# A change to a kernel

A Trainium2 kernel in Tile for eight cores. Each change is traced through the code before it is run; then its result is given, and at the end why.

## The inputs

From the reference program:

~~~python
D_MODEL = 1024
BATCH = 1
SEQ = 256
DEPTH = 2
N_A_LAYERS = DEPTH // 2
N_B_LAYERS = DEPTH - N_A_LAYERS
NORM_EPS = 1e-6
MEM_LEN = 256
MEM_HEADS = 4
MEM_HEAD_DIM = D_MODEL // 8
MEM_WIDTH = MEM_HEADS * MEM_HEAD_DIM
SSD_HEAD_DIM = 64
SSD_INNER = 3 * D_MODEL // 2
SSD_HEADS = SSD_INNER // SSD_HEAD_DIM
SSD_GROUPS = 4
SSD_STATE = 128
CONV_WIDTH = 4
SSD_CHUNK = 128
DT_MIN = 1e-3
DT_MAX = 1e-1
CONV_CH = SSD_INNER + 2 * SSD_GROUPS * SSD_STATE
A_IN_WIDTH = SSD_INNER + CONV_CH + SSD_HEADS + MEM_WIDTH
A_MIX_WIDTH = SSD_INNER + MEM_WIDTH
HEAD_DIM = 64
Q_HEADS = D_MODEL // HEAD_DIM
KV_HEADS = 4
WINDOW = 128
ATTN_BLOCK = 128
ROT_DIM = HEAD_DIM // 4
ROPE_THETA = 500000.0
Q_WIDTH = Q_HEADS * HEAD_DIM
KV_WIDTH = KV_HEADS * HEAD_DIM
B_MIX_WIDTH = Q_WIDTH + MEM_WIDTH
N_EXPERT_GROUPS = 4
EXPERTS_PER_GROUP = 8
N_EXPERTS = N_EXPERT_GROUPS * EXPERTS_PER_GROUP
TOP_K_IN_GROUP = 2
D_EXPERT = D_MODEL // 2
kernel_name = 'yoco_ssd_swa_sink_memory_hmoe'
~~~

The reference program's inputs, by name, type and shape, before any split over the cores:

~~~text
x: bfloat16 [1, 256, 1024]
mem: bfloat16 [1, 256, 1024]
a_norm_w: bfloat16 [1, 1024]
a_in_w: bfloat16 [1, 1024, 4632]
a_conv_w: bfloat16 [1, 4, 2560]
a_conv_b: bfloat16 [1, 2560]
a_dt_bias: bfloat16 [1, 24]
a_a_log: bfloat16 [1, 24]
a_d_skip: bfloat16 [1, 24]
a_gnorm_w: bfloat16 [1, 1536]
a_out_w: bfloat16 [1, 2048, 1024]
kv_norm_w: bfloat16 [1024]
w_kv: bfloat16 [1024, 512]
b_norm_w: bfloat16 [1, 1024]
b_in_w: bfloat16 [1, 1024, 1536]
b_sinks: bfloat16 [1, 16]
b_out_w: bfloat16 [1, 1536, 1024]
mem_norm_w: bfloat16 [2, 1024]
mem_w_kv: bfloat16 [2, 1024, 1024]
ffn_norm_w: bfloat16 [2, 1024]
router_group_w: bfloat16 [2, 1024, 4]
router_group_b: bfloat16 [2, 4]
router_expert_w: bfloat16 [2, 1024, 32]
router_expert_b: bfloat16 [2, 32]
w_gate: bfloat16 [2, 32, 1024, 512]
w_up: bfloat16 [2, 32, 1024, 512]
w_down: bfloat16 [2, 32, 512, 1024]
final_norm_w: bfloat16 [1024]
~~~

## The kernel

This version passes the check below.

~~~python
import math
from contextlib import ExitStack, contextmanager
import ml_dtypes
import numpy as np
import concourse.bass as bass
from concourse import mybir
BF = mybir.dt.bfloat16
F32 = mybir.dt.float32
F16 = mybir.dt.float16
I32 = mybir.dt.int32
ACT = mybir.ActivationFunctionType
ALU = mybir.AluOpType
AX = mybir.AxisListType
GROUPS = [list(range(8))]
EPS = 1e-6
CAP = 64
NEG = -30000.0
P = 128
def input_shard_spec():
    e8 = (None, ("core_a", "core_b", "hbm"), None, None)
    return {"w_gate": e8, "w_up": e8, "w_down": e8}
def _consts16():
    u = np.arange(P)[:, None]
    c = np.arange(P)[None, :]
    key = (u // 64) * 16 + u % 16
    n16, n80 = np.arange(16)[None, :], np.arange(80)[None, :]
    parts = {
        "ident": (u == c),
        "tri": (u <= c),
        "b16": (n16 == u % 16),
        "b80": (n80 == 64 * ((u // 16) % 2) + (u % 16)),
        "iota": np.broadcast_to(np.arange(1, CAP + 1)[None, :], (P, CAP)),
        "bsum": (key == key.T),
        "bsel": (key == np.arange(32)[None, :]),
        "perm": (c % 64 < 16) & (u // 64 == c // 64) & (u % 64 == (c % 64 + 8) % 16),
    }
    off, arrs, n = {}, [], 0
    for k, a in parts.items():
        off[k] = (n, a.shape[1])
        n += a.shape[1]
        arrs.append(a.astype(np.float32))
    return off, np.concatenate(arrs, 1).astype(np.float16)
def _half_consts():
    i = np.arange(8, dtype=np.float64)
    inv = 500000.0 ** (-2.0 * i / 16)
    outs_f, outs_m = [], []
    for half in range(2):
        def tab(base):
            pos = base + np.arange(P)
            ang = inv[:, None] * pos[None, :]
            cs = np.ones((64, P))
            sn = np.zeros((64, P))
            cs[0:8], cs[8:16] = np.cos(ang), np.cos(ang)
            sn[0:8], sn[8:16] = -np.sin(ang), np.sin(ang)
            return np.concatenate([cs, cs]), np.concatenate([sn, sn])
        (c0, s0), (c1, s1), (cq, sq) = tab(0), tab(P), tab(P * half)
        outs_f.append(np.concatenate([c0, c1, cq, s0, s1, sq], 1))
        t = np.arange(P)[:, None]
        s = np.arange(P)[None, :]
        causal = np.where(s <= t, 0.0, 8 * NEG)
        shut = np.full((P, P), 8 * NEG)
        outs_m.append(np.concatenate([np.where(s > t, 0.0, 8 * NEG), causal] if half else [causal, shut], 1))
    return (np.stack(outs_f).astype(np.float16),
            np.stack(outs_m).astype(np.float32).astype(ml_dtypes.bfloat16))
def kernel(tc, ins, outs):
    with ExitStack() as es:
        _body(tc, ins, outs[0], es)
def _body(tc, ins, out, es):
    nc = tc.nc
    pe, ve, ac, gp, sp = nc.tensor, nc.vector, nc.scalar, nc.gpsimd, nc.sync
    es.enter_context(nc.allow_low_precision(reason="half-precision activations"))
    cst = es.enter_context(tc.sbuf_pool(name="cst", bufs=1))
    wt = es.enter_context(tc.sbuf_pool(name="wt", bufs=1))
    ps = es.enter_context(tc.psum_pool(name="ps", bufs=1))
    wk = [None]
    pid_s = sp.partition_id()
    g_s = sp.snap(pid_s // 2)
    h_s = sp.snap(pid_s % 2)
    pid_g = gp.partition_id()
    g_g = gp.snap(pid_g // 2)
    h_g = gp.snap(pid_g % 2)
    uid = [0]
    def sb(shape, dt=F16, pool=None, tag=None, bufs=1):
        uid[0] += 1
        return (pool or wk[0]).tile(shape, dt, name=f"t{uid[0]}", tag=tag or f"t{uid[0]}", bufs=bufs)
    def psm(shape, dt=F32):
        uid[0] += 1
        return ps.tile(shape, dt, name=f"p{uid[0]}", tag="sm", bufs=4)
    def psb(shape, dt=F32):
        uid[0] += 1
        return ps.tile(shape, dt, name=f"p{uid[0]}", tag="hb", bufs=4)
    es.enter_context(tc.manual_schedule())
    phase_n = [0]
    @contextmanager
    def phase():
        phase_n[0] += 1
        with tc.sbuf_pool(name=f"ph{phase_n[0]}", bufs=1, reuse_waits="tile") as p:
            wk[0] = p
            yield
        wk[0] = None
    ph = ExitStack()
    ph.enter_context(phase())
    def next_phase():
        ph.close()
        ph.enter_context(phase())
    rx = {"rv": sb([P, 1024], pool=cst), "XT": sb([P, 8, 2, P], pool=cst), "ye": sb([P, 2, 4, 256], BF, pool=cst),
          "xe": sb([P, 2, 4, 256], pool=cst), "gt": sb([P, 2, 5], F32, pool=cst), "ry": sb([P, 2, 1024], pool=cst)}
    keys = ["rv0", "rv1", "XT", "ye"] + [f"{k}{l}" for k in ("xe", "gt", "ry") for l in range(2)]
    cc = es.enter_context(tc.collective(replica_groups=GROUPS, shared_outs=[t[:] for t in rx.values()], sems=len(keys)))
    rsem = dict(zip(keys, cc.sems))
    for key in keys:
        rx.setdefault(key, rx.get(key[:2]))
    rinc = {}
    def send(key, dst, src, **kw):
        rinc[key] = sum(cc.remote_dma_broadcast_einops(d, s, remote_sem=rsem[key], **kw) for d, s in zip(dst, src))
    def recv(key):
        cc.wait_inc(rsem[key], rinc[key], acquire=[rx[key][:]])
        return rx[key]
    coff, carr = _consts16()
    farr, marr = _half_consts()
    c16_d = nc.inline_tensor(carr, name="c16_tab")
    cf_d = nc.inline_tensor(farr, name="cf_tab")
    cm_d = nc.inline_tensor(marr, name="cm_tab")
    hi_d = nc.inline_tensor(np.array([[0], [1]], np.int32), name="hi_tab")
    hf_d = nc.inline_tensor(np.stack([np.zeros((P, 1)), np.ones((P, 1))]).astype(np.float32), name="hf_tab")
    SYNC = mybir.DependencyInfo(mybir.DependencyClass.Sync, mybir.DependencyReason.DATA)
    stream = []
    hold = [None]
    def ld(dst, src, depth=2):
        d = sp.dma_start(out=dst, in_=src)
        if len(stream) >= depth:
            tc.add_manual_dep(d.ins, stream[-depth].ins.name, SYNC, reason="bounded load queue")
        if hold[0] is not None:
            tc.add_manual_dep(d.ins, hold[0].ins.name, SYNC, reason="exchange goes first")
            hold[0] = None
        stream.append(d)
    def gate(inst):
        hold[0] = inst
    x2d = ins["x"][0]
    a_in = ins["a_in_w"][0]
    xm = sb([P, 1024], BF)
    xp = sb([P, 1024], BF)
    cc16 = sb([P, carr.shape[1]], pool=cst)
    vrA = sb([32, P], BF)
    vrB = sb([48, P], BF)
    cw = ins["a_conv_w"][0]
    cbias = ins["a_conv_b"]
    hit = sb([1, 1], I32, pool=cst)
    gp.dma_start(out=hit[:], in_=hi_d[bass.ds(h_g, 1), :])
    hft = sb([P, 1], F32, pool=cst)
    gp.dma_start(out=hft[:], in_=hf_d[bass.ds(h_g, 1), :, :].rearrange("a p c -> (a p) c"))
    ve.memset(vrA[:], 0.0)
    sp.dma_start(out=xm[:], in_=x2d[bass.ds(h_s * 128, 128), :])
    ac.dma_start(out=vrA[0:8, :], in_=ins["a_norm_w"][0].rearrange("(k p) -> k p", p=P))
    ac.dma_start(out=cc16[:, 0:256], in_=c16_d[:, 0:256])
    ac.dma_start(out=xp[:], in_=x2d[0:128, :])
    ac.dma_start(out=cc16[:, 256:], in_=c16_d[:, 256:])
    cwt = sb([4, 640], BF)
    sp.dma_start(out=cwt[:, 0:384], in_=cw[:, bass.ds(g_s * 384, 384)])
    gp.dma_start(out=cwt[:, 384:512], in_=cw[:, bass.ds(g_g * 128 + 1536, 128)])
    gp.dma_start(out=cwt[:, 512:640], in_=cw[:, bass.ds(g_g * 128 + 2048, 128)])
    gp.dma_start(out=vrA[8:11, :], in_=ins["a_gnorm_w"][0, bass.ds(g_g * 384, 384)].rearrange("(b p) -> b p", p=P))
    def kp(src):
        return src.rearrange("(k p) c -> p k c", p=P)
    def wcol(src, n, width, key):
        t = sb([P, n, width], BF, pool=wt, tag=key)
        ld(t[:], kp(src))
        return t
    w_dt = wcol(a_in[:, bass.ds(g_s * 6 + 4096, 6)], 8, 6, "w_dt")
    w_x = wcol(a_in[:, bass.ds(g_s * 384 + 1536, 384)], 8, 384, "w_x")
    w_bc = sb([P, 8, 256], BF, pool=wt, tag="w_bc")
    ld(w_bc[:, :, 0:128], kp(a_in[:, bass.ds(g_s * 128 + 3072, 128)]))
    ld(w_bc[:, :, 128:256], kp(a_in[:, bass.ds(g_s * 128 + 3584, 128)]))
    def bcast(src_row, n, np_=P):
        t = sb([np_, n], BF, pool=cst)
        gp.dma_start(out=t[:], in_=src_row.partition_broadcast(np_))
        return t
    dtb = bcast(ins["a_dt_bias"][0, bass.ds(g_g * 6, 6)], 6)
    alog = bcast(ins["a_a_log"][0, bass.ds(g_g * 6, 6)], 6)
    cbx = sb([1, 640], BF, pool=cst)
    gp.dma_start(out=cbx[:, 0:384], in_=cbias[:, bass.ds(g_g * 384, 384)])
    gp.dma_start(out=cbx[:, 384:512], in_=cbias[:, bass.ds(g_g * 128 + 1536, 128)])
    gp.dma_start(out=cbx[:, 512:640], in_=cbias[:, bass.ds(g_g * 128 + 2048, 128)])
    nhalf = sb([P, 2], F32, pool=cst)
    gp.memset(nhalf[:], -0.5)
    U = [sb([P, 259]) for _ in range(5)]
    for b in range(4):
        gp.memset(U[b][:, 0:3], 0.0)
    mem_t = [sb([P, 1024], BF, pool=cst) for i in range(2)]
    for i in range(2):
        ld(mem_t[i][:], ins["mem"][0, 128 * i:128 * i + 128, :])
    def memw_load(l):
        t = sb([P, 8, 256], BF, pool=wt, tag="memw")
        src = ins["mem_w_kv"][l]
        ld(t[:, :, 0:128], kp(src[:, bass.ds(g_s * 128, 128)]))
        ld(t[:, :, 128:256], kp(src[:, bass.ds(g_s * 128 + 512, 128)]))
        return t
    memw = [memw_load(0)]
    w_qm = wcol(a_in[:, bass.ds(g_s * 128 + 4120, 128)], 8, 128, "w_qm")
    w_z = wcol(a_in[:, bass.ds(g_s * 384, 384)], 8, 384, "w_z")
    a_out = ins["a_out_w"][0]
    w_oy = sb([P, 3, 1024], BF, pool=wt, tag="w_oy")
    ld(w_oy[:], a_out[bass.ds(g_s * 384, 384), :].rearrange("(b p) c -> p b c", p=P))
    w_om = sb([P, 1024], BF, pool=wt, tag="w_om")
    ld(w_om[:], a_out[bass.ds(g_s * 128 + 1536, 128), :])
    rw, rb = [], []
    def router_load(l):
        t = sb([P, 8, 36], BF, pool=cst)
        sp.dma_start(out=t[:, :, 0:4], in_=kp(ins["router_group_w"][l]))
        sp.dma_start(out=t[:, :, 4:36], in_=kp(ins["router_expert_w"][l]))
        rw.append(t)
    router_load(0)
    NW = 9
    moew = [[{}, {}], [{}, {}]]
    def expert_loads(l):
        for pair in range(2):
            for nm, src in (("g", ins["w_gate"]), ("u", ins["w_up"]), ("d", ins["w_down"])):
                for e in (2 * pair, 2 * pair + 1):
                    shape = [P, 4, 1024] if nm == "d" else [P, 8, 512]
                    late = nm == "d" and pair == 1
                    if late:
                        t = wk[0].tile(shape, BF, name=f"we{l}{nm}{e}", tag=f"we{e}", bufs=1)
                    else:
                        t = wt.tile(shape, BF, name=f"we{l}{nm}{e}", tag="we", bufs=NW)
                    ld(t[:], src[l, e].rearrange("(k p) f -> p k f", p=P))
                    moew[l][pair][nm, e] = t
                    yield
    eq = [expert_loads(0), expert_loads(1)]
    def load_next(l, n):
        for _ in range(n):
            next(eq[l], None)
    load_next(0, 4)
    bw = {}
    def load_b1():
        bw["q"] = wcol(ins["b_in_w"][0][:, bass.ds(g_s * 256, 256)], 8, 256, "w_z")
        bw["x"] = sb([P, 8, 256], BF, pool=wt, tag="w_bc")
        for o, src, n in ((0, ins["b_in_w"][0][:, bass.ds(g_s * 128 + 1024, 128)], 128),
                          (128, ins["w_kv"][:, bass.ds(g_s * 64, 64)], 64), (192, ins["w_kv"][:, bass.ds(g_s * 64 + 256, 64)], 64)):
            ld(bw["x"][:, :, o:o + n], kp(src))
        memw.append(memw_load(1))
    cf = sb([P, 768], pool=cst)
    swm = sb([P, 256], BF, pool=cst)
    flw = sb([P, 256], BF, pool=cst)
    def load_b2():
        ld(cf[:], cf_d[bass.ds(h_s, 1), :, :].rearrange("a p c -> (a p) c"))
        bw["m"] = sb([P, 1024], BF, pool=wt, tag="w_om")
        ld(bw["m"][:], ins["b_out_w"][0][bass.ds(g_s * 128 + 1024, 128), :])
        bw["a"] = sb([P, 2, 1024], BF, pool=wt, tag="w_qm2")
        ld(bw["a"][:], ins["b_out_w"][0][bass.ds(g_s * 256, 256), :].rearrange("(b p) c -> p b c", p=P))
        sp.dma_start(out=swm[:], in_=cm_d[bass.ds(h_s, 1), :, :].rearrange("a p c -> (a p) c"))
        router_load(1)
        for j in range(2):
            for q in range(4):
                sp.dma_start(out=flw[64 * j + 16 * q:64 * j + 16 * q + 16, :],
                             in_=ins["final_norm_w"][256 * q:256 * q + 256].partition_broadcast(16))
    VA = {"an": 0, "gw": 8}
    VB = {"mn": 0, "bn": 16, "kn": 24, "fn": 32}
    def C(name):
        o, n = coff[name]
        return cc16[:, o:o + n]
    ident, tri = C("ident"), cc16[:, coff["tri"][0]:coff["tri"][0] + 128]
    ones = sb([P, P], pool=cst)
    wband = sb([P, 256], pool=cst)
    w2 = sb([P, 256], pool=cst)
    wz = sb([P, 512], pool=cst)
    ve.memset(wz[:], 0.0)
    ve.memset(ones[:], 1.0)
    ones = ones[:]
    def warm(n):
        if n:
            t = psb([P, 512])
            for i in range(n):
                pe.matmul(t[:], wz[:, 0:128], wz[:], start=True, stop=True)
    def rstd_of(ss, n, pool=None):
        np_, w = ss.shape[0], ss.shape[1]
        ms = sb([np_, w], F32)
        ve.tensor_scalar(ms[:], ss, 1.0 / n, EPS, ALU.mult, ALU.add)
        r = sb([np_, w], F32, pool=pool)
        gp.tensor_tensor(r[:], ms[:], nhalf[0:np_, 0:w], op=ALU.pow)
        return r
    def actdummy(func):
        t = sb([1, 2], F32, pool=cst, tag="adum")
        ac.activation(t[:], wz[0:1, 0:2], func)
    warm(11)
    actdummy(ACT.Softplus)
    idb = sb([P, P], BF, pool=cst)
    ve.tensor_copy(idb[:], ident)
    ss2 = sb([P, 2], F32)
    junk = sb([P, 1024], tag="mxs", bufs=1)
    ac.activation(junk[:], xm[:], ACT.Square, accum_out=ss2[:, 1:2])
    vpsA = psm([P, 52], BF)
    pe.transpose(vpsA[:, 0:32], vrA[:], idb[0:32, 0:32])
    for b in range(5):
        pe.transpose(vpsA[:, 32 + 4 * b:36 + 4 * b], cwt[:, 128 * b:128 * b + 128], idb[0:4, 0:4])
    vA = sb([P, 52], F32, pool=cst)
    ve.tensor_copy(vA[:], vpsA[:])
    junk2 = sb([P, 1024], tag="mxs", bufs=1)
    ve.scalar_tensor_tensor(junk2[:], xp[:], 1.0, xp[:], ALU.mult, ALU.mult, accum_out=ss2[:, 0:1])
    stri = sb([P, P], pool=cst)
    neg = sb([P, P], pool=cst)
    slt = sb([P, P], pool=cst)
    bsum = sb([P, 160], F32, pool=cst)
    def derive():
        gp.tensor_copy(wband[:, 128:144], C("b16"))
        gp.tensor_copy(w2[:, 128:208], C("b80"))
        gp.tensor_tensor(slt[:], tri, ident, op=ALU.subtract)
        o = coff["bsum"][0]
        gp.tensor_copy(bsum[:], cc16[:, o:o + 160])
    xT = sb([P, 8, 256])
    r2 = rstd_of(ss2[:], 1024)
    gp.dma_start(out=vrB[0:16, :], in_=ins["mem_norm_w"].rearrange("l (k p) -> (l k) p", p=P))
    gp.dma_start(out=vrB[16:24, :], in_=ins["b_norm_w"][0].rearrange("(k p) -> k p", p=P))
    gp.dma_start(out=vrB[24:32, :], in_=ins["kv_norm_w"].rearrange("(k p) -> k p", p=P))
    gp.dma_start(out=vrB[32:48, :], in_=ins["ffn_norm_w"].rearrange("l (k p) -> (l k) p", p=P))
    gp.tensor_scalar(stri[:], tri, 0.5, None, ALU.is_lt)
    gp.tensor_scalar(neg[:], tri, 0.5, NEG, ALU.is_lt, ALU.mult)
    r_m, r_p = r2[:, 1:2], r2[:, 0:1]
    for hh in range(2):
        for t, src in ((1, xm), (0, xp)):
            tp = psm([P, 4, P], BF)
            for k in range(4):
                kk = hh * 4 + k
                pe.transpose(tp[:, k, :], src[:, 128 * kk:128 * kk + 128], idb[:])
            dst = xT[:, 4 * hh:4 * hh + 4, 128 * t:128 * t + 128]
            if t == 1:
                ve.tensor_tensor(dst, tp[:], vA[:, 4 * hh:4 * hh + 4].unsqueeze(2).to_broadcast([P, 4, P]), op=ALU.mult)
            else:
                for k in range(4):
                    ac.activation(dst[:, k, :], tp[:, k, :], ACT.Copy, scale=vA[:, 4 * hh + k:4 * hh + k + 1])
        warm(1 + hh)
    dgr = sb([P, 2, P])
    ve.tensor_scalar(dgr[:, 0, :], ident, r_p, hft[:], ALU.mult, ALU.mult)
    ve.tensor_scalar(dgr[:, 1, :], ident, r_m, None, ALU.mult)
    diag = sb([P, 5, 4, P])
    def mkdiag(b):
        if b >= 3:
            gp.tensor_tensor(diag[:, b], ident.unsqueeze(1).to_broadcast([P, 4, P]),
                             vA[:, 32 + 4 * b:36 + 4 * b].unsqueeze(2).to_broadcast([P, 4, P]), op=ALU.mult)
            return
        for j in range(4):
            c = 32 + 4 * b + j
            ve.tensor_scalar(diag[:, b, j, :], ident, vA[:, c:c + 1], None, ALU.mult)
    mkdiag(3)
    mkdiag(4)
    dps = psm([P, 2, 6])
    for t in (1, 0):
        for k in range(8):
            pe.matmul(dps[:, t, :], xT[:, k, 128 * t:128 * t + 128], w_dt[:, k, :], start=(k == 0), stop=(k == 7))
    rps = psm([P, 256])
    pe.matmul(rps[:], ones, dgr[:].rearrange("p t c -> p (t c)"), start=True, stop=True)
    rbc = sb([P, 256], F32)
    ac.copy(rbc[:], rps[:])
    dtx = sb([P, 2, 6], F32)
    for t in range(2):
        ve.scalar_tensor_tensor(dtx[:, t, :], dps[:, t, :], r2[:, t:t + 1], dtb[:], ALU.mult, ALU.add)
    dt = sb([P, 2, 6], F32)
    ac.activation(dt[:], dtx[:], ACT.Softplus)
    av = sb([P, 6], F32)
    ac.activation(av[:], alog[:], ACT.Exp)
    mkdiag(0)
    def proj(b):
        if b < 4:
            pp = psm([P, 256])
            for k in range(8):
                lhs = w_x[:, k, 128 * b:128 * b + 128] if b < 3 else w_bc[:, k, 0:128]
                pe.matmul(pp[:], lhs, xT[:, k, :], start=(k == 0), stop=(k == 7))
            ve.tensor_tensor(U[b][:, 3:259], pp[:], rbc[:], op=ALU.mult)
        else:
            pp = psm([P, 131])
            for k in range(8):
                pe.matmul(pp[:], w_bc[:, k, 128:256], xT[:, k, 125:256], start=(k == 0), stop=(k == 7))
            ve.tensor_tensor(U[4][:, 128:259], pp[:], rbc[:, 125:256], op=ALU.mult)
    proj(0)
    adt = sb([P, 2, 6], F32)
    ve.scalar_tensor_tensor(adt[:], dt[:], -1.0, av[:].unsqueeze(1).to_broadcast([P, 2, 6]), ALU.mult, ALU.mult)
    ahi = sb([P, 2, 6])
    ve.tensor_copy(ahi[:], adt[:])
    alo = sb([P, 2, 6])
    ve.tensor_tensor(alo[:], adt[:], ahi[:], op=ALU.subtract)
    mkdiag(1)
    proj(1)
    mkdiag(2)
    proj(2)
    aps = psm([P, 12])
    pe.matmul(aps[:, 0:6], tri, ahi[:, 1, :], start=True, stop=False)
    pe.matmul(aps[:, 0:6], tri, alo[:, 1, :], start=False, stop=True)
    pe.matmul(aps[:, 6:12], stri[:], ahi[:, 0, :], start=True, stop=False)
    pe.matmul(aps[:, 6:12], stri[:], alo[:, 0, :], start=False, stop=True)
    e12 = sb([P, 12], F32)
    ac.activation(e12[:], aps[:], ACT.Exp)
    nac = sb([P, 6], F32)
    ve.tensor_scalar(nac[:], aps[:, 0:6], -1.0, None, ALU.mult)
    sps = [psb([P, 512]) for _ in range(2)]
    for hh in range(2):
        for h3 in range(3):
            h = 3 * hh + h3
            o = sps[hh][:, 128 * h3:128 * h3 + 128]
            pe.matmul(o, ahi[:, 1, h:h + 1].to_broadcast([P, P]), tri, start=True, stop=False)
            pe.matmul(o, alo[:, 1, h:h + 1].to_broadcast([P, P]), tri, start=False, stop=False)
            pe.matmul(o, ident, neg[:], start=False, stop=True)
    E = sb([P, 6, P])
    def expE(h):
        ac.activation(E[:, h, :], sps[h // 3][:, 128 * (h % 3):128 * (h % 3) + 128], ACT.Exp, bias=nac[:, h:h + 1])
    def silu2(dst, src, scale=0.5):
        n = src.shape[-1]
        t = sb([P, n], F32, tag=f"sl{n}", bufs=2)
        ac.activation(t[:], src, ACT.Tanh, scale=scale)
        ve.scalar_tensor_tensor(dst, t[:], 1.0, src, ALU.add, ALU.mult)
    xc = [None, None]
    def xconv(t):
        pp = psm([P, 384])
        for b in range(3):
            o = pp[:, 128 * b:128 * b + 128]
            for j in range(4):
                pe.matmul(o, U[b][:, 128 * t + j:128 * t + j + 128], diag[:, b, j, :], start=(j == 0), stop=False)
            pe.matmul(o, ones[0:1, :], cbx[:, 128 * b:128 * b + 128], start=False, stop=True)
        xx = sb([P, 6, 64])
        silu2(xx[:].rearrange("p h d -> p (h d)"), pp[:])
        xc[t] = xx
    vpsB = psm([P, 48], BF)
    pe.transpose(vpsB[:], vrB[:], idb[0:48, 0:48])
    vB_ = sb([P, 48], F32, pool=cst)
    ve.tensor_copy(vB_[:], vpsB[:])
    def VC(key, i=0, n=8):
        return vB_[:, VB[key] + i:VB[key] + i + n]
    def mem_T(l):
        mT = sb([P, 8, 256], pool=cst, tag="mT")
        for i in range(2):
            for hh in range(2):
                tp = psm([P, 4, P], BF)
                for k in range(4):
                    kk = hh * 4 + k
                    pe.transpose(tp[:, k, :], mem_t[i][:, 128 * kk:128 * kk + 128], idb[:])
                dst = mT[:, 4 * hh:4 * hh + 4, 128 * i:128 * i + 128]
                if hh == 0 or i == 1:
                    ve.tensor_tensor(dst, tp[:], VC("mn", 8 * l + 4 * hh, 4).unsqueeze(2).to_broadcast([P, 4, P]), op=ALU.mult)
                else:
                    for k in range(4):
                        c = VB["mn"] + 8 * l + 4 + k
                        ac.activation(dst[:, k, :], tp[:, k, :], ACT.Copy, scale=vB_[:, c:c + 1])
        return mT
    def mem_kv(l, mT):
        kp_ = psm([P, 256])
        for k in range(8):
            pe.matmul(kp_[:], memw[l][:, k, 0:128], mT[:, k, :], start=(k == 0), stop=(k == 7))
        kT = sb([P, 256], pool=cst)
        ve.tensor_tensor(kT[:], kp_[:], mrbc[:], op=ALU.mult)
        vp = psm([P, 2, P])
        for i in range(2):
            for k in range(8):
                pe.matmul(vp[:, i, :], mT[:, k, 128 * i:128 * i + 128], memw[l][:, k, 128:256], start=(k == 0), stop=(k == 7))
        vm = sb([P, 2, P], pool=cst)
        for i in range(2):
            ac.activation(vm[:, i, :], vp[:, i, :], ACT.Copy, scale=mr[:, i:i + 1])
        return kT, vm
    mss = sb([P, 2], F32)
    for i in range(2):
        jm = sb([P, 1024], tag="mxs", bufs=1)
        ac.activation(jm[:], mem_t[i][:], ACT.Square, accum_out=mss[:, i:i + 1])
    mr = rstd_of(mss[:], 1024, cst)
    dsk = bcast(ins["a_d_skip"][0, bass.ds(g_g * 6, 6)], 6)
    x32 = sb([32, 1024], BF, pool=cst)
    for j in range(2):
        gp.dma_start(out=x32[16 * j:16 * j + 16, :], in_=x2d[bass.ds(pid_g * 16 + 128 * j, 16), :])
    gp.memset(wband[:], 0.0)
    gp.memset(w2[:], 0.0)
    derive()
    proj(3)
    proj(4)
    mT0 = mem_T(0)
    dgm = sb([P, 2, P])
    for i in range(2):
        ve.tensor_scalar(dgm[:, i, :], ident, mr[:, i:i + 1], None, ALU.mult)
    xconv(1)
    mps = psm([P, 256])
    pe.matmul(mps[:], ones, dgm[:].rearrange("p t c -> p (t c)"), start=True, stop=True)
    mrbc = sb([P, 256], F32, pool=cst)
    ac.copy(mrbc[:], mps[:])
    BT = sb([P, 256])
    pp = psm([P, 256])
    for j in range(4):
        pe.matmul(pp[:], diag[:, 3, j, :], U[3][:, j:j + 256], start=(j == 0), stop=False)
    pe.matmul(pp[:], cbx[:, 384:512], ones[0:1, :].unsqueeze(1).to_broadcast([1, 2, P]), start=False, stop=True)
    silu2(BT[:], pp[:])
    dh = sb([P, 6], F32)
    ve.tensor_scalar(dh[:], dsk[:], 0.5, None, ALU.mult)
    CT = sb([P, P])
    pp = psm([P, P])
    for j in range(4):
        pe.matmul(pp[:], diag[:, 4, j, :], U[4][:, 128 + j:256 + j], start=(j == 0), stop=False)
    pe.matmul(pp[:], cbx[:, 512:640], ones[0:1, :], start=False, stop=True)
    silu2(CT[:], pp[:])
    for h in range(3):
        expE(h)
    xconv(0)
    cps = psm([P, 2, P])
    for t in range(2):
        pe.matmul(cps[:, t, :], BT[:, 128 * t:128 * t + 128], CT[:], start=True, stop=True)
    CB = sb([P, 2, P])
    ac.activation(CB[:], cps[:], ACT.Copy, scale=0.125)
    xdt = sb([P, 6, 64])
    gp.tensor_tensor(xdt[:], xc[1][:], dt[:, 1, :].unsqueeze(2).to_broadcast([P, 6, 64]), op=ALU.mult)
    xD = sb([P, 6, 64])
    gp.tensor_tensor(xD[:], xc[1][:], dh[:].unsqueeze(2).to_broadcast([P, 6, 64]), op=ALU.mult)
    for h in range(3, 6):
        expE(h)
    w1 = sb([P, 6], F32)
    ve.scalar_tensor_tensor(w1[:], e12[:, 6:12], hft[:], dt[:, 0, :], ALU.mult, ALU.mult)
    xs1 = sb([P, 6, 64])
    ve.tensor_tensor(xs1[:], xc[0][:], w1[:].unsqueeze(2).to_broadcast([P, 6, 64]), op=ALU.mult)
    M = sb([P, 6, P])
    ve.tensor_tensor(M[:], E[:], CB[:, 1, :].unsqueeze(1).to_broadcast([P, 6, P]), op=ALU.mult)
    kv0 = mem_kv(0, mT0)
    zp = psm([P, 384])
    for k in range(8):
        pe.matmul(zp[:], xT[:, k, 128:256], w_z[:, k, :], start=(k == 0), stop=(k == 7))
    rh = sb([P, 1], F32)
    ve.tensor_scalar(rh[:], r_m, 0.5, None, ALU.mult)
    def mem_scores(qT, kT):
        s = psm([P, 256])
        pe.matmul(s[:], qT, kT[:], start=True, stop=True)
        sc = 128 ** -0.5
        nm = sb([P, 1], F32)
        ve.tensor_reduce(nm[:], s[:], axis=AX.X, op=ALU.max, negate=True)
        nms = sb([P, 1], F32)
        ve.tensor_scalar(nms[:], nm[:], sc, None, ALU.mult)
        pr = sb([P, 256], F32, tag="mpr")
        sm = sb([P, 1], F32)
        ac.activation(pr[:], s[:], ACT.Exp, scale=sc, bias=nms[:], accum_out=sm[:])
        return pr, sm
    def mem_norm(pr, sm):
        ri = sb([P, 1], F32)
        ve.reciprocal(ri[:], sm[:])
        pn = sb([P, 256], tag="mpn")
        ve.tensor_scalar(pn[:], pr[:], ri[:], None, ALU.mult)
        return pn
    def mem_out(pn, vm):
        tp = psm([P, 2, P], F16)
        for i in range(2):
            pe.transpose(tp[:, i, :], pn[:, 128 * i:128 * i + 128], ident)
        pT = sb([P, 2, P], tag="mpT")
        ve.tensor_copy(pT[:], tp[:])
        o = psm([P, P])
        for i in range(2):
            pe.matmul(o[:], vm[:, i, :], pT[:, i, :], start=(i == 0), stop=(i == 1))
        mo = sb([P, P], tag="mo")
        ac.copy(mo[:], o[:])
        return mo
    qp = psm([P, P])
    for k in range(8):
        pe.matmul(qp[:], w_qm[:, k, :], xT[:, k, 128:256], start=(k == 0), stop=(k == 7))
    qmT = sb([P, P])
    ve.tensor_tensor(qmT[:], qp[:], rbc[:, 128:256], op=ALU.mult)
    mpr = mem_scores(qmT[:], kv0[0])
    zt = sb([P, 384], F32)
    ac.activation(zt[:], zp[:], ACT.Tanh, scale=rh[:])
    yo = psm([P, 6, 64])
    pe.matmul(yo[:].rearrange("p h d -> p (h d)"), CB[:, 0, :], xs1[:].rearrange("p h d -> p (h d)"), start=True, stop=True)
    yd = psm([P, 6, 64])
    for h in range(6):
        pe.matmul(yd[:, h, :], M[:, h, :], xdt[:, h, :], start=True, stop=False)
        pe.matmul(yd[:, h, :], ident, xD[:, h, :], start=False, stop=True)
    mpn = mem_norm(*mpr)
    y1 = sb([P, 6, 64], F32)
    ve.tensor_tensor(y1[:], yo[:], e12[:, 0:6].unsqueeze(2).to_broadcast([P, 6, 64]), op=ALU.mult)
    y2 = sb([P, 384], F32)
    ve.tensor_tensor(y2[:], y1[:].rearrange("p h d -> p (h d)"), yd[:].rearrange("p h d -> p (h d)"), op=ALU.add)
    zs = sb([P, 384])
    ve.scalar_tensor_tensor(zs[:], zt[:], 1.0, zp[:], ALU.add, ALU.mult)
    y3 = sb([P, 384])
    ve.scalar_tensor_tensor(y3[:], y2[:], r_m, zs[:], ALU.mult, ALU.mult)
    moA = mem_out(mpn, kv0[1])
    ssy = sb([P, 1], F32)
    jy = sb([P, 384])
    ac.activation(jy[:], y3[:], ACT.Square, scale=0.5, accum_out=ssy[:])
    ry = rstd_of(ssy[:], 384)
    rys = sb([P, 1], F32)
    yT = sb([P, 3, P])
    tpy = psm([P, 3, P], F16)
    for b in range(3):
        pe.transpose(tpy[:, b, :], y3[:, 128 * b:128 * b + 128], ident)
    ve.tensor_tensor(yT[:], tpy[:], vA[:, VA["gw"]:VA["gw"] + 3].unsqueeze(2).to_broadcast([P, 3, P]), op=ALU.mult)
    ve.tensor_scalar(rys[:], ry[:], 0.5, None, ALU.mult)
    snk = bcast(ins["b_sinks"][0, bass.ds(g_g * 4, 4)], 4)
    for l in range(2):
        t = sb([32, 36], BF, pool=cst)
        gp.dma_start(out=t[:, 0:4], in_=ins["router_group_b"][l].partition_broadcast(32))
        gp.dma_start(out=t[:, 4:36], in_=ins["router_expert_b"][l].partition_broadcast(32))
        rb.append(t)
    msb = sb([P, 1024], F32)
    pa = sb([P, 1024])
    mps_ = [psb([P, 512]) for _ in range(2)]
    for n in range(2):
        pe.matmul(mps_[n][:], moA[:], w_om[:, 512 * n:512 * n + 512], start=True, stop=True)
        ac.copy(msb[:, 512 * n:512 * n + 512], mps_[n][:])
    yps = [psb([P, 512]) for _ in range(2)]
    for n in range(2):
        sl = slice(512 * n, 512 * n + 512)
        for b in range(3):
            pe.matmul(yps[n][:], yT[:, b, :], w_oy[:, b, sl], start=(b == 0), stop=(b == 2))
        last = ve.scalar_tensor_tensor(pa[:, sl], yps[n][:], rys[:], msb[:, sl], ALU.mult, ALU.add)
    gate(last)
    def add_res(hp, h_in):
        h = sb([P, 256], F32, pool=cst)
        ve.tensor_tensor(h[:], hp[:], h_in[:], op=ALU.add)
        h16 = sb([P, 256], pool=cst, tag="h16")
        ac.copy(h16[:], h[:])
        return h, h16
    def sumsq(h):
        junk = sb([P, 256], tag="hj")
        ss = sb([P, 1], F32)
        ve.scalar_tensor_tensor(junk[:], h[:], 1.0, h[:], ALU.mult, ALU.mult, accum_out=ss[:])
        return ss
    def rstd_a(h):
        ss = sumsq(h)
        bp = psm([P, 1])
        pe.matmul(bp[:], bsum[:, 0:128], ss[:], start=True, stop=True)
        return rstd_of(bp[:], 1024)
    def add_res0(hp):
        h = sb([P, 256], F32, pool=cst)
        ve.tensor_copy(h[:], hp[:])
        h16 = sb([P, 256], pool=cst, tag="h16")
        ac.copy(h16[:], hp[:])
        return h, h16
    def mixer_rs(pa, h_in):
        key = "rv0" if h_in is None else "rv1"
        rv = rx[key]
        send(key, [rv[:]], [pa[:]], rearrange="R (S p) f -> S (R p) f")
        recv(key)
        warm(6)
        hp = psm([P, 256])
        if h_in is None:
            for q in range(4):
                pe.matmul(hp[:], w2[0:32, 128 - 16 * q:256 - 16 * q], x32[:, 256 * q:256 * q + 256], start=(q == 0), stop=False)
        for q in range(4):
            pe.matmul(hp[:], w2[:, 128 - 16 * q:256 - 16 * q], rv[:, 256 * q:256 * q + 256],
                      start=(q == 0 and h_in is not None), stop=(q == 3))
        return add_res0(hp) if h_in is None else add_res(hp, h_in)
    last_t2 = [None]
    def trans2(src):
        tp = psm([P, 2, P], F16)
        for b in range(2):
            pe.transpose(tp[:, b, :], src[:, 128 * b:128 * b + 128], ident)
        t = sb([P, 2, P], tag="trA")
        for b in range(2):
            last_t2[0] = (ac.copy if b else ve.tensor_copy)(t[:, b, :].rearrange("f (q j p) -> f q j p", q=4, j=2),
                                               tp[:, b, :].rearrange("f (j q p) -> f q j p", j=2, q=4))
        return t
    def overflow(l, key, gt, xe, yacc):
        H2 = 96
        io2 = sb([P, H2], tag="io2")
        oh2, og2 = sb([P, 2, H2], tag="oh2"), sb([P, 2, H2], tag="og2")
        xg2 = sb([P, 8, H2], tag="xg2")
        gT2 = sb([H2, 2, P], tag="gT2")
        wg2 = [sb([P, 8, P], BF, tag=f"wg2{z}") for z in range(2)]
        wd2 = sb([P, 512], BF, tag="wd2")
        sg2, he2 = sb([P, H2], F32, tag="sg2"), sb([P, 4, H2], tag="he2")
        yx2 = sb([H2, 512], tag="yx2")
        for c in range(2):
            for m in range(0, H2, 32):
                ve.tensor_scalar(io2[:, m:m + 32], C("iota")[:, 0:32], float(CAP + H2 * c + m), None, ALU.add)
            for e in range(4):
                for j in range(2):
                    ve.tensor_scalar(oh2[:, j], io2[:], key[:, j, e:e + 1], gt[:, j, 4:5], ALU.is_equal, ALU.mult)
                    ve.tensor_scalar(og2[:, j], io2[:], key[:, j, e:e + 1], gt[:, j, e:e + 1], ALU.is_equal, ALU.mult)
                for k in range(8):
                    g2 = psm([P, H2])
                    for j in range(2):
                        pe.matmul(g2[:], xe[:, j, k // 2, 128 * (k % 2):128 * (k % 2) + 128], oh2[:, j], start=(j == 0), stop=(j == 1))
                    q = VB["fn"] + 8 * l + k
                    ve.tensor_scalar(xg2[:, k, :], g2[:], vB_[:, q:q + 1], None, ALU.mult)
                t2 = psm([H2, 2, P], F16)
                for j in range(2):
                    pe.transpose(t2[:, j, :], og2[:, j], ident)
                ve.tensor_copy(gT2[:], t2[:])
                for f in range(4):
                    fs = slice(128 * f, 128 * f + 128)
                    ds = []
                    for w, src in zip(wg2, (ins["w_gate"], ins["w_up"])):
                        gp.dma_start(out=w[:], in_=src[l, e][:, fs].rearrange("(k p) c -> p k c", p=P))
                        d = psm([P, H2])
                        for k in range(8):
                            pe.matmul(d[:], w[:, k, :], xg2[:, k, :], start=(k == 0), stop=(k == 7))
                        ds.append(d)
                    ac.activation(sg2[:], ds[0][:], ACT.Silu)
                    ve.tensor_tensor(he2[:, f], sg2[:], ds[1][:], op=ALU.mult)
                for n in range(2):
                    sl = slice(512 * n, 512 * n + 512)
                    acc = psm([H2, 512])
                    for f in range(4):
                        gp.dma_start(out=wd2[:], in_=ins["w_down"][l, e][128 * f:128 * f + 128, sl])
                        pe.matmul(acc[:], he2[:, f], wd2[:], start=(f == 0), stop=(f == 3))
                    ve.tensor_copy(yx2[:], acc[:])
                    for j in range(2):
                        pe.matmul(yacc[j][n][:], gT2[:, j], yx2[:], start=(c == 0 and e == 0), stop=False)
    def moe(l, h, h16):
        xe, gt = rx[f"xe{l}"], rx[f"gt{l}"]
        send(f"xe{l}", [xe[:, j] for j in range(2)], [h16[64 * j:64 * j + 64, :] for j in range(2)],
             repeat="R (q p) f -> S (R p) q f", sizes={"q": 4})
        ss = sumsq(h)
        xt = trans2(h16)
        sp_ = psm([32, 1])
        pe.matmul(sp_[:], bsum[:, 128:160], ss[:], start=True, stop=True)
        r32 = rstd_of(sp_[:], 1024)
        lp = psm([32, 36])
        for q in range(4):
            for b in range(2):
                pe.matmul(lp[:], xt[:, b, 32 * q:32 * q + 32], rwf[l][:, 2 * q + b, :], start=(q == 0 and b == 0), stop=(q == 3 and b == 1))
        gts = sb([32, 8, 5], F32, tag="gts")
        gp.tensor_copy(gts[:, :, 4:5], r32[:].unsqueeze(1).to_broadcast([32, 8, 1]))
        lg = sb([32, 36], F32, tag="lg")
        ve.scalar_tensor_tensor(lg[:], lp[:], r32[:], rb[l][:], ALU.mult, ALU.add)
        gm = sb([32, 1], F32, tag="gm")
        ve.tensor_reduce(gm[:], lg[:, 0:4], axis=AX.X, op=ALU.max)
        pen = sb([32, 4], F32, tag="pen")
        ve.tensor_scalar(pen[:], lg[:, 0:4], gm[:], -1e30, ALU.is_lt, ALU.mult)
        ml = sb([32, 4, 8], F32, tag="ml")
        ve.tensor_tensor(ml[:], lg[:, 4:36].rearrange("p (g e) -> p g e", g=4), pen[:].unsqueeze(2).to_broadcast([32, 4, 8]), op=ALU.add)
        mlf = ml[:].rearrange("p g e -> p (g e)")
        m8 = sb([32, 8], F32, tag="m8")
        ve.max(m8[:], mlf)
        ed = sb([32, 32], F32, tag="ed")
        ve.tensor_scalar(ed[:], mlf, m8[:, 0:1], None, ALU.subtract)
        ee = sb([32, 32], F32, tag="ee")
        ac.activation(ee[:], ed[:], ACT.Exp)
        gd = sb([32, 4], F32, tag="gd")
        ve.tensor_scalar(gd[:], lg[:, 0:4], gm[:], None, ALU.subtract)
        ge = sb([32, 4], F32, tag="ge")
        gs = sb([32, 1], F32, tag="gs")
        ac.activation(ge[:], gd[:], ACT.Exp, accum_out=gs[:])
        se = sb([32, 32], F32, tag="se")
        ssum = sb([32, 1], F32, tag="ssum")
        ve.scalar_tensor_tensor(se[:], mlf, m8[:, 1:2], ee[:], ALU.is_ge, ALU.mult, accum_out=ssum[:])
        den = sb([32, 1], F32, tag="den")
        ve.tensor_tensor(den[:], ssum[:], gs[:], op=ALU.mult)
        rec = sb([32, 1], F32, tag="rec")
        ve.reciprocal(rec[:], den[:])
        gate(ve.tensor_scalar(gts[:, :, 0:4], se[:].rearrange("p (s e) -> p s e", s=8), rec[:], None, ALU.mult))
        load_next(l, 12)
        if l == 0:
            load_b1()
        gflat = gts[:].rearrange("p s e -> p (s e)")
        send(f"gt{l}", [gt[:, j, :] for j in range(2)], [gflat[16 * j:16 * j + 16, :] for j in range(2)],
             rearrange="R p (S e) -> S (R p) e")
        recv(f"gt{l}")
        recv(f"xe{l}")
        warm(11)
        mk = sb([P, 2, 4], tag="mk")
        ve.tensor_scalar(mk[:], gt[:, :, 0:4], 0.0, None, ALU.is_gt)
        pp = psm([P, 3, 4])
        pe.matmul(pp[:, 0, :], slt[:], mk[:, 0, :], start=True, stop=True)
        pe.matmul(pp[:, 1, :], ones, mk[:, 0, :], start=True, stop=False)
        pe.matmul(pp[:, 1, :], slt[:], mk[:, 1, :], start=False, stop=True)
        pe.matmul(pp[:, 2, :], ones, mk[:, 0, :], start=True, stop=False)
        pe.matmul(pp[:, 2, :], ones, mk[:, 1, :], start=False, stop=True)
        warm(3)
        key = sb([P, 2, 4], F32, tag="key")
        ve.scalar_tensor_tensor(key[:], pp[:, 0:2], 1.0, mk[:], ALU.add, ALU.mult)
        oh = sb([P, 2, 4, CAP], tag="oh")
        og = sb([P, 2, 4, CAP], tag="og")
        for j in range(2):
            for e in range(4):
                ve.tensor_scalar(oh[:, j, e, :], C("iota"), key[:, j, e:e + 1], gt[:, j, 4:5], ALU.is_equal, ALU.mult)
                gp.tensor_scalar(og[:, j, e, :], C("iota"), key[:, j, e:e + 1], gt[:, j, e:e + 1], ALU.is_equal, ALU.mult)
        xg = sb([P, 8, 4 * CAP], tag="xg")
        big = sb([1, 1], F32, tag="big")
        ve.tensor_reduce(big[:], pp[0:1, 2, :], axis=AX.X, op=ALU.max)
        flag = sb([1, 1], I32, tag="flag")
        ve.tensor_scalar(flag[:], big[:], float(CAP) + 0.5, None, ALU.is_gt)
        gps_ = [(psb if k % 2 else psm)([P, 256]) for k in range(8)]
        for j in range(2):
            for k in range(8):
                pe.matmul(gps_[k][:], xe[:, j, k // 2, 128 * (k % 2):128 * (k % 2) + 128],
                          oh[:, j].rearrange("p e c -> p (e c)"), start=(j == 0), stop=(j == 1))
        for k in range(8):
            c = VB["fn"] + 8 * l + k
            if k % 2 == 0:
                ve.tensor_scalar(xg[:, k, :], gps_[k][:], vB_[:, c:c + 1], None, ALU.mult)
            else:
                ac.activation(xg[:, k, :], gps_[k][:], ACT.Copy, scale=vB_[:, c:c + 1])
        ENG = [mybir.EngineType.PE, mybir.EngineType.DVE, mybir.EngineType.Activation, mybir.EngineType.Pool]
        over = nc.values_load(flag[0:1, 0:1], engines=ENG, min_val=0, max_val=1,
                              skip_runtime_bounds_check_because="a comparison gives 0 or 1")
        over = {e: over for e in ENG}
        tc.switch_hint(over, 2, label=f"over{l}")
        yacc = [[psb([P, 512]) for _ in range(2)] for _ in range(2)]
        gT = sb([P, 2, 2, P], tag="gT")
        hes, hTs, yxs, sgs, pus = {}, {}, {}, {}, {}
        def up(pr, nm):
            d = psm([P, 512])
            for k in range(8):
                for i in range(2):
                    e = 2 * pr + i
                    pe.matmul(d[64 * i:64 * i + 64, :], xg[:, k, CAP * e:CAP * e + CAP], moew[l][pr][nm, e][:, k, :],
                              start=(k == 0), stop=(k == 7))
            if nm == "g":
                sgs[pr] = sb([P, 512], F32, tag="sg", bufs=2)
                ac.activation(sgs[pr][:], d[:], ACT.Silu)
            else:
                hes[pr] = sb([P, 512], tag="he", bufs=2)
                ve.tensor_tensor(hes[pr][:], sgs[pr][:], d[:], op=ALU.mult)
        def turn(pr):
            tp = psm([P, 4, P], F16)
            for f in range(4):
                pe.transpose(tp[:, f, :], hes[pr][:, 128 * f:128 * f + 128], ident)
            hTs[pr] = sb([P, 4, P], tag="heT", bufs=2)
            ve.tensor_copy(hTs[pr][:], tp[:])
        def down(pr, ns=(0, 1)):
            if 0 in ns:
                yxs[pr] = sb([P, 1024], tag="yx", bufs=2)
            for n in ns:
                dp = psm([P, 512])
                for f in range(4):
                    for i in range(2):
                        e = 2 * pr + i
                        pe.matmul(dp[64 * i:64 * i + 64, :], hTs[pr][:, f, 64 * i:64 * i + 64],
                                  moew[l][pr]["d", e][:, f, 512 * n:512 * n + 512], start=(f == 0), stop=(f == 3))
                (ac.copy if n else ve.tensor_copy)(yxs[pr][:, 512 * n:512 * n + 512], dp[:])
        def scatter(pr, n, first):
            for j in range(2):
                pe.matmul(yacc[j][n][:], gT[:, pr, j, :], yxs[pr][:, 512 * n:512 * n + 512], start=first, stop=(pr == 1))
        up(0, "g")
        up(0, "u")
        gps = psm([P, 2, 2, P], F16)
        for p2 in range(2):
            for j in range(2):
                pe.transpose(gps[:, p2, j, :], og[:, j, 2 * p2:2 * p2 + 2, :].rearrange("p e c -> p (e c)"), ident)
        ac.copy(gT[:], gps[:])
        for arm in tc.Switch(over, 2, hint=f"over{l}"):
            if arm:
                overflow(l, key, gt, xe, yacc)
            up(1, "g")
            turn(0)
            up(1, "u")
            down(0)
            turn(1)
            scatter(0, 0, not arm)
            scatter(0, 1, not arm)
            down(1, (0,))
            down(1, (1,))
            scatter(1, 0, False)
            scatter(1, 1, False)
        ys = [sb([P, 1024], tag=f"ysb{j}") for j in range(2)]
        rvs = [rx[f"ry{l}"][:, j] for j in range(2)]
        for n in range(2):
            for j in range(2):
                last = (ac.copy if j else ve.tensor_copy)(ys[j][:, 512 * n:512 * n + 512], yacc[j][n][:])
        gate(last)
        actdummy(ACT.Exp)
        if l == 0:
            load_b2()
        send(f"ry{l}", rvs, [t[:] for t in ys], rearrange="R (S p) f -> S (R p) f")
        recv(f"ry{l}")
        if l == 0:
            fold_b()
            warm(8)
        else:
            warm(6)
        hp = psm([P, 256])
        for j in range(2):
            for q in range(4):
                o = 64 * j + 16 * q
                pe.matmul(hp[:], wband[:, 128 - o:256 - o], rvs[j][:, 256 * q:256 * q + 256],
                          start=(j == 0 and q == 0), stop=(j == 1 and q == 3))
        return hp
    rwf = []
    fw = {}
    def fold_b():
        fw["q"] = sb([P, 8, 256], pool=wt, tag="w_x")
        fw["x"] = sb([P, 8, 256], pool=wt, tag="w_oy")
        ve.tensor_tensor(fw["q"][:], bw["q"][:], VC("bn").unsqueeze(2).to_broadcast([P, 8, 256]), op=ALU.mult)
        ve.tensor_tensor(fw["x"][:, :, 0:128], bw["x"][:, :, 0:128], VC("bn").unsqueeze(2).to_broadcast([P, 8, 128]), op=ALU.mult)
        gp.tensor_tensor(fw["x"][:, :, 128:256], bw["x"][:, :, 128:256], VC("kn").unsqueeze(2).to_broadcast([P, 8, 128]), op=ALU.mult)
    def fold_router(l):
        t = sb([P, 8, 36], pool=cst)
        gp.tensor_tensor(t[:], rw[l][:], VC("fn", 8 * l).unsqueeze(2).to_broadcast([P, 8, 36]), op=ALU.mult)
        rwf.append(t)
    fold_router(0)
    load_next(0, 2)
    h1, h1b = mixer_rs(pa, None)
    next_phase()
    h2, h2b = add_res(moe(0, h1, h1b), h1)
    next_phase()
    rh2 = rstd_a(h2)
    xr = sb([P, 256], tag="xnA")
    ve.tensor_scalar(xr[:], h2[:], rh2[:], None, ALU.mult)
    xrT = trans2(xr)
    gate(last_t2[0])
    load_next(1, 5)
    XT = rx["XT"]
    send("XT", [XT[:]], [xrT[:]], repeat="R f b c -> S f R b c")
    kv1 = mem_kv(1, mem_T(1))
    nsn, sn = sb([P, 4], F32), sb([P, 4], F32)
    ve.tensor_copy(sn[:].rearrange("p (a b) -> p a b", a=2), snk[:].rearrange("p (b a) -> p a b", a=2))
    ve.tensor_scalar(nsn[:], sn[:], -1.0, None, ALU.mult)
    h_v = nc.values_load(hit[0:1, 0:1], engines=[mybir.EngineType.DVE], min_val=0, max_val=1,
                         skip_runtime_bounds_check_because="the table holds 0 and 1")
    recv("XT")
    xq = sb([P, 2, 4, 8, 16])
    for b in range(2):
        ve.tensor_copy(xq[:, b], XT[:, :, b, :].rearrange("f r (q c) -> f q r c", q=4)[:, :, :, bass.ds(h_v * 16, 16)])
    def every(k):
        return XT[:, :, k % 2, 32 * (k // 2):32 * (k // 2) + 32].rearrange("f r (t c) -> f t r c", t=2)
    def own(k):
        return xq[:, k % 2, k // 2].rearrange("f r c -> f (r c)")
    ka = psm([P, 256])
    for k in range(8):
        for i in range(2):
            pe.matmul(ka[64 * i:64 * i + 64, :], fw["x"][:, k, 128:192], every(k), start=(k == 0), stop=(k == 7))
    k16 = sb([P, 256])
    ac.copy(k16[:], ka[:])
    qa = psm([P, 2, P])
    for b in range(2):
        for k in range(8):
            pe.matmul(qa[:, b, :], fw["q"][:, k, 128 * b:128 * b + 128], own(k), start=(k == 0), stop=(k == 7))
    q16 = sb([P, 2, P])
    ac.copy(q16[:], qa[:])
    kr = psb([P, 256])
    pe.matmul(kr[:], C("perm"), k16[:], start=True, stop=True)
    k1, k2, kT = (sb([P, 256], F32 if z < 2 else F16) for z in range(3))
    ve.tensor_tensor(k1[:], ka[:], cf[:, 0:256], op=ALU.mult)
    ve.tensor_tensor(k2[:], kr[:], cf[:, 384:640], op=ALU.mult)
    ve.tensor_tensor(kT[:], k1[:], k2[:], op=ALU.add)
    qp = psm([P, P])
    for k in range(8):
        pe.matmul(qp[:], fw["x"][:, k, 0:128], own(k), start=(k == 0), stop=(k == 7))
    qmB = sb([P, P])
    ac.copy(qmB[:], qp[:])
    qr = psb([P, 2, P])
    pe.matmul(qr[:].rearrange("p t c -> p (t c)"), C("perm"), q16[:].rearrange("p t c -> p (t c)"), start=True, stop=True)
    qt = [sb([P, 2, P]) for _ in range(2)]
    for t, src, o in ((qt[0], qa, 256), (qt[1], qr, 640)):
        ve.tensor_tensor(t[:], src[:], cf[:, o:o + 128].unsqueeze(1).to_broadcast([P, 2, P]), op=ALU.mult)
    vtp = psm([64, 256])
    for k in range(8):
        pe.matmul(vtp[:], fw["x"][:, k, 192:256], every(k), start=(k == 0), stop=(k == 7))
    vT = sb([64, 256])
    ac.copy(vT[:], vtp[:])
    vp = psm([P, 2, 64], F16)
    for t in range(2):
        pe.transpose(vp[:, t, :], vT[:, 128 * t:128 * t + 128], ident[0:64, 0:64])
    vB = sb([P, 2, 64])
    ac.copy(vB[:], vp[:])
    mprB = mem_scores(qmB[:], kv1[0])
    sc = 64 ** -0.5
    sps_ = [psb([P, 2, 256]) for _ in range(2)]
    for b in range(2):
        for i in range(2):
            ro = 64 * i
            pe.matmul(sps_[i][:, b, :], ident, swm[:], start=True, stop=False)
            for z in range(2):
                pe.matmul(sps_[i][:, b, :], qt[z][ro:ro + 64, b, :], kT[ro:ro + 64, :], start=False, stop=(z == 1))
    warm(4)
    pr_ = [sb([P, 2, 256]) for _ in range(2)]
    sm, sx, nx = (sb([P, 4], F32) for _ in range(3))
    mx = sb([P, 4], F32)
    for i in range(2):
        sl = slice(2 * i, 2 * i + 2)
        ve.tensor_reduce(mx[:, sl], sps_[i][:], axis=AX.X, op=ALU.max, negate=True)
        ve.scalar_tensor_tensor(nx[:, sl], mx[:, sl], sc, nsn[:, sl], ALU.mult, ALU.min)
        for b in range(2):
            ac.activation(pr_[i][:, b, :], sps_[i][:, b, :], ACT.Exp, scale=sc, bias=nx[:, 2 * i + b:2 * i + b + 1],
                          accum_out=sm[:, 2 * i + b:2 * i + b + 1])
    mpnB = mem_norm(*mprB)
    sd = sb([P, 4], F32)
    ve.tensor_tensor(sd[:], sn[:], nx[:], op=ALU.add)
    ac.activation(sx[:], sd[:], ACT.Exp)
    moB = mem_out(mpnB, kv1[1])
    dn, ri = sb([P, 4], F32), sb([P, 4], F32)
    ve.tensor_tensor(dn[:], sm[:], sx[:], op=ALU.add)
    ve.reciprocal(ri[:], dn[:])
    op = psm([P, 2, P])
    oT = sb([P, 2, P])
    pn = [sb([P, 2, 256]) for _ in range(2)]
    tps = [psm([P, 2, 2, P], F16) for _ in range(2)]
    pTs = [sb([P, 2, 2, P]) for _ in range(2)]
    for i in range(2):
        for b in range(2):
            ve.tensor_scalar(pn[i][:, b, :], pr_[i][:, b, :], ri[:, 2 * i + b:2 * i + b + 1], None, ALU.mult)
            for t in range(2):
                pe.transpose(tps[i][:, t, b, :], pn[i][:, b, 128 * t:128 * t + 128], ident)
    ve.tensor_copy(pTs[0][:], tps[0][:])
    ac.copy(pTs[1][:], tps[1][:])
    yps = [psb([P, 512]) for _ in range(2)]
    for n in range(2):
        pe.matmul(yps[n][:], moB[:], bw["m"][:, 512 * n:512 * n + 512], start=True, stop=False)
    for i in range(2):
        for t in range(2):
            pe.matmul(op[64 * i:64 * i + 64].rearrange("d b c -> d (b c)"), vB[:, t, :], pTs[i][:, t].rearrange("p b c -> p (b c)"),
                      start=(t == 0), stop=(t == 1))
    warm(1)
    ve.tensor_copy(oT[0:64], op[0:64])
    ac.copy(oT[64:128], op[64:128])
    pb = sb([P, 1024])
    for n in range(2):
        sl = slice(512 * n, 512 * n + 512)
        for b in range(2):
            pe.matmul(yps[n][:], oT[:, b, :], bw["a"][:, b, sl], start=False, stop=(b == 1))
        last = (ac.copy if n else ve.tensor_copy)(pb[:, sl], yps[n][:])
    gate(last)
    fold_router(1)
    load_next(1, 2)
    h3, h3b = mixer_rs(pb, h2)
    next_phase()
    h4, _ = add_res(moe(1, h3, h3b), h3)
    rf = rstd_a(h4)
    yf = sb([P, 256], BF, tag="yf")
    ve.scalar_tensor_tensor(yf[:], h4[:], rf[:], flw[:], ALU.mult, ALU.mult)
    ye = rx["ye"]
    send("ye", [ye[:, j] for j in range(2)], [yf[64 * j:64 * j + 64, :] for j in range(2)],
         repeat="R (q p) f -> S (R p) q f", sizes={"q": 4})
    recv("ye")
    for j in range(2):
        (sp if j else ac).dma_start(out=out[0, 128 * j:128 * j + 128, :], in_=ye[:, j].rearrange("t q f -> t (q f)"))
    ph.close()
~~~

## The check

Each version is built for the chip and then run in the instruction-level simulator with its race detector on. The run must end, and the outputs must be finite and agree with the reference within bounds. A version can fail by a data race, a semaphore race, a deadlock, NaN or inf, wrong values, a read of memory that it has not written, or a refusal by the build. The simulator fills memory that was never written with NaN and refuses most reads of bytes that still belong to an earlier tile. Tile gives a tile its slot at its first write; tiles of one tag take their slots in the order in which the code first writes them, while other ready work may be reordered; a deadlock over slots is found when the kernel is built.

## Change 1, to the kernel above

~~~diff
--- before.py
+++ after.py
@@ -826,20 +826,20 @@
             for j in range(2):
                 pe.transpose(gps[:, p2, j, :], og[:, j, 2 * p2:2 * p2 + 2, :].rearrange("p e c -> p (e c)"), ident)
         ac.copy(gT[:], gps[:])
+        up(1, "g")
+        turn(0)
+        up(1, "u")
         for arm in tc.Switch(over, 2, hint=f"over{l}"):
             if arm:
                 overflow(l, key, gt, xe, yacc)
-            up(1, "g")
-            turn(0)
-            up(1, "u")
             down(0)
             turn(1)
             scatter(0, 0, not arm)
             scatter(0, 1, not arm)
-            down(1, (0,))
-            down(1, (1,))
-            scatter(1, 0, False)
-            scatter(1, 1, False)
+        down(1, (0,))
+        down(1, (1,))
+        scatter(1, 0, False)
+        scatter(1, 1, False)
         ys = [sb([P, 1024], tag=f"ysb{j}") for j in range(2)]
         rvs = [rx[f"ry{l}"][:, j] for j in range(2)]
         for n in range(2):
~~~

### Trace

1. The diff has two hunks in `moe`, run for l = 0 and l = 1.
 - Hunk a lifts `up(1, "g")`, `turn(0)` and `up(1, "u")` out of the arms to before `tc.Switch`. It touches PSUM tag `sm`, SBUF tags `sg`, `he`, `heT` (two slots each), `xg`, and the pair-1 gate and up weights.
 - Hunk b drops `down(1, (0,))`, `down(1, (1,))`, `scatter(1, 0, False)` and `scatter(1, 1, False)` out of the arms to after the switch. It touches `hTs[1]`, `yxs[1]`, the pair-1 `d` weights, `gT`, `yacc` and tag `sm`.
 - Left in the arms: `overflow` (arm 1 only), `down(0)`, `turn(1)`, `scatter(0, 0)`, `scatter(0, 1)`.

2. Hunk a, weights. Are the pair-1 gate and up weights loaded by then? `expert_loads` yields g0 g1 u0 u1 d0 d1 g2 g3 u2 u3 into tag `we` with `NW = 9`, so the tenth tile (u3) takes the slot of g0. The only readers of g0 are the matmuls of `up(0, "g")`, which stay ahead of `up(1, "u")`. The load is issued from `sp`, and `sp` is not in `ENG`, so it is not held by the branch. For l = 1, `load_next(1, 5)`, `load_next(1, 2)` and `load_next(l, 12)` trace all twelve before the use. No cycle appears here.

3. Hunk a, PSUM. The `sm` tiles in order are: gate 0, up 0, `gps`, gate 1, the transpose tile of `turn(0)`, up 1. With four slots, gate 1 needs the fourth slot or a freed one, the transpose tile needs gate 0 evacuated by the Silu, and up 1 needs up 0 evacuated by `ve.tensor_tensor(hes[pr][:], sgs[pr][:], d[:], op=ALU.mult)`. Each of these readers is traced earlier and depends on nothing later. The slots turn over.

4. Hunk a, SBUF. `sg` holds pr 0 and pr 1, two slots; `he` holds pr 0 and pr 1, two slots. `hes[1]` is now one tile written before the branch, and both arms read that same object in `turn(1)`. `hTs[0]` is likewise one tile, written before the branch by `ve.tensor_copy(hTs[pr][:], tp[:])` and read by `down(0)` in either arm. The operands and engines are those of the old lines: PE writes PSUM, ScalarE and VectorE read PSUM into SBUF. These moved reads all have a writer on both paths.

5. Hunk b, `yacc`. Does the accumulation survive the split? `yacc` is built before the switch, so all arms name the same four tiles. In arm 0, `scatter(0, n, not arm)` has start = True for each `yacc[j][n]`, j = 0, 1 and n = 0, 1. In arm 1, `overflow` starts each at c = 0, e = 0 and `scatter(0, n, False)` adds. After the join, `scatter(1, n, False)` adds with start = False. By the Trainium skill's page on PSUM, a matmul without the first flag adds where the written bit is set; the bits were set by the start over the full [128, 512] output, and each tile is a whole 2 KiB bank. Stop = True falls at pr = 1. The sums stay correct as far as `yacc` goes.

6. Hunk b, `yxs` and the late weights. `yxs[0]` is created in `down(0)` in each arm and read only by `scatter(0, ...)` of that arm. `yxs[1]` is created after the join by `down(1, (0,))`, since `0 in ns`, and `down(1, (1,))` fills columns 512 to 1023 of the same tile before `scatter(1, 1)` reads them. The `d` tiles for e = 2, 3 are in `moew[l][1]`, created before the branch. All of these have a writer under the same name.

7. Hunk b, `hTs[1]`. Which tile does `down(1)` now read? The loop `for arm in tc.Switch(over, 2, ...)` runs its Python body once for each arm while tracing. Taking the arms in order:
 - arm = 0: `turn(1)` executes `hTs[pr] = sb([P, 4, P], tag="heT", bufs=2)`, a new tile; call it A. `ve.tensor_copy(hTs[pr][:], tp[:])` writes A.
 - arm = 1: `turn(1)` executes the same line and makes another tile, B. The dict entry `hTs[1]` is overwritten with B, and the copy in arm 1 writes B.
 - after the loop: `down(1, (0,))` uses `hTs[pr][:, f, 64 * i:64 * i + 64]` with pr = 1, that is B.
 So A is written in arm 0 and read by nobody, and the only writer of B is an instruction inside arm 1. `sb` raises `uid` on each call, so A and B have different names and are distinct tiles.

8. Did the old code have the same exposure? There the reads of `hTs[1]` stood in the same arm body as `turn(1)`, so arm 0 read A and arm 1 read B. Only `yacc`, made outside, crossed the join. The diff makes an arm-local tile cross it.

9. What does the run see when `over` is 0? The flag is 1 only when some expert of the core has more than `CAP` = 64 tokens; 256 tokens with two experts each out of 32 average 16 per expert, so arm 0 is the ordinary path, though the inputs are not printed. On that path `down(1)` reads B, whose first write was skipped. Two placements are conceivable for tag `heT` with two slots, where `hTs[0]` holds one:
 - B lands where A did. The bytes hold the right values, but they were written as A and belong to A, an earlier tile.
 - B lands in the slot of `hTs[0]`, should that slot be free by then. Then the bytes are the transposed activations of pair 0 and belong to `hTs[0]`.
 In each case the read by TensorE is of bytes that B never wrote on this path and that still belong to another tile. The simulator refuses such a read. How `tc.Switch` restores slot state between arms is not printed, so the placement stays open.

10. Could another failure come earlier? A build refusal for a tile live out of one arm only is conceivable, but no printed line shows such a check. A slot deadlock would need a holder waiting on a later tile: A has no readers and frees at its write, `hTs[0]` is last read by `down(0)`, and B by `down(1)`. No cycle is visible. If ownership were not checked, the second placement would give wrong values for the pair-1 experts, and the first would give correct ones.

11. Weighing: the moved matmuls, slots, weights and `yacc` flags hold up. The fault is that `hTs[1]` is rebound per arm and then read after the join, so on the non-overflow path the read meets a tile without a write. The forecast is a refused read of another tile's bytes in layer 0's `down(1, (0,))`. Wrong values or a refusal by the builder come behind it, and a pass only if both arms' tiles share a slot and the ownership check lets the read through.

Verdict before the run: it reads memory that it has not written, or goes out of bounds (chance of passing: 9 in 100).

### Result

The version read memory that it had not written, or went out of bounds.

~~~text
concourse.bass_interp.WorkerFailure: Worker process crashed during simulation: 1 (exit code 1), 2 (exit code 1), 3 (exit code 1), 4 (exit code 1), 5 (exit code 1), 6 (exit code 1), 7 (exit code 1), 8 (exit code 1)
Worker 1 raised RuntimeError: Attempt to read data for sbuf tensor t401_2315 (id: 191) accessed memory that's potentially conflicting with
- t233_1050 (line 85, id: 178)
(The other workers' errors are in this exception's `raised`, and on stderr.)
~~~

## Trying a fix

Step 7 found it, and step 9's first placement holds. `t401_2315` is B, `t233_1050` is A: between them arm 1 makes 163 `overflow` tiles and five more, 168 = 401 - 233. The join needs one tile written on both paths; hoisting `turn(1)` gives it.

~~~diff
--- before.py
+++ after.py
@@ -830,9 +830,9 @@
         turn(0)
         up(1, "u")
+        turn(1)
         for arm in tc.Switch(over, 2, hint=f"over{l}"):
             if arm:
                 overflow(l, key, gt, xe, yacc)
             down(0)
-            turn(1)
             scatter(0, 0, not arm)
             scatter(0, 1, not arm)
~~~

`hTs[1]` becomes one tile written before the branch, so `down(1)` reads its own bytes after either arm. `heT` holds exactly its two tiles, and the seventh `sm` tile follows `gps`, freed by the copy into `gT`. The remaining risk is what the first error hid: `yacc` accumulating across the join, and `yx` and `sm` slots passing from arms to later tiles. The baseline already carries `yacc` and `sm` across, so a pass is likely. Chance of passing: 85 in 100.

The patched version passed the check.

The run confirms that with `turn(1)` before the switch `down(1)` reads a written tile, and that `yacc`, `yx` and `sm` cross the join within the check; the patched version was not run on a chip. It cures the fault. It gives up the place of `turn(1)` behind `down(0)`, so its wait for `hes[1]` now precedes `down(0)`. Creating the tile of `hTs[1]` before the switch and leaving its write to `turn(1)` in each arm, as `yacc` does, should also satisfy the rule and keep that place. Neither hunk was tested alone.

## Why change 1 failed

The rule comes from the stated check: most reads of bytes that still belong to another tile are refused, and a tile owns its bytes only through a write to that tile. Before the change each read of `hTs[1]` stood in the arm that had made and written it.

Where the two slots coincide, the bytes hold the right values. Whether a chip orders arm 0's copy before the matmul is not printed; harm is unclear, not run.

The trace in hindsight. Step 7 decided it. Step 9 left two placements open, and the message settles the first: arm 1's tile lay over arm 0's, not over `hTs[0]`. It also settles step 10's doubt: no build refusal or slot deadlock came first. Step 9's choice of the ordinary arm rested on inputs that are not printed, and slot placement on an unprinted `tc.Switch`; the message fits arm 0 having run. Steps 2 to 6, which held the moved weights, slots and `yacc` flags sound, agree with the pass of the patched version.

To carry over. When a read moves from inside a `tc.Switch` arm to after the join, check that it reads one tile that is written on every path; a Python name rebound per arm keeps only the last traced arm's tile.
